# A change to a kernel

A Trainium2 kernel in raw Bass. Each change is traced through the code before it is run; then its result is given, and at the end why.

## The inputs

From the reference program:

~~~python
D_MODEL = 1024
BATCH = 1
SEQ = 256
DEPTH = 4
CTX_LEN = 256
GRID_W = 64
N_MIXERS = 3
EPS = 1e-6
NA_HEADS = 16
NA_HEAD_DIM = D_MODEL // NA_HEADS
NA_KH = 8
NA_KW = 16
NA_SCALE = NA_HEAD_DIM ** -0.5
RET_HEADS = 4
RET_QK_DIM = D_MODEL // RET_HEADS
RET_V_DIM = 2 * D_MODEL // RET_HEADS
RET_CHUNK = 128
ROPE_BASE = 10000.0
CONV_WIDTH = 31
FFN_HIDDEN = 2816
FFN_CONV_WIDTH = 3
N_NA_LAYERS = (DEPTH + 2) // 3
N_RET_LAYERS = (DEPTH + 1) // 3
N_CONV_LAYERS = DEPTH // 3
kernel_name = 'hybrid_na_retnet_conformer_dit'
F32 = jnp.float32
_drawn_inputs = setup_inputs
def setup_inputs(seed: int = 0) -> dict:
    key = jax.random.key(seed)
    ks = iter(jax.random.split(key, 48))
    D = D_MODEL
    def nrm(shape, scale):
        return jax.random.normal(next(ks), shape, F32) * scale
    base_logit = jnp.log(jnp.power(2.0, 5.0 + jnp.arange(RET_HEADS, dtype=F32)) - 1.0)
    return {
        'x': nrm((BATCH, SEQ, D), 1.0),
        'c': nrm((BATCH, D), 1.0),
        'ctx': nrm((BATCH, CTX_LEN, D), 1.0),
        'c_ctx': nrm((D,), 1.0),
        'ada_w': nrm((DEPTH, D, 6 * D), D ** -0.5),
        'ada_b': nrm((DEPTH, 6 * D), 0.02),
        'norm_mix': 1.0 + nrm((DEPTH, D), 0.1),
        'norm_ffn': 1.0 + nrm((DEPTH, D), 0.1),
        'na_w_qkv': nrm((N_NA_LAYERS, D, 3 * D), D ** -0.5),
        'na_w_o': nrm((N_NA_LAYERS, D, D), D ** -0.5),
        'na_q_gain': 1.0 + nrm((N_NA_LAYERS, NA_HEAD_DIM), 0.1),
        'na_k_gain': 1.0 + nrm((N_NA_LAYERS, NA_HEAD_DIM), 0.1),
        'na_rpb': nrm((N_NA_LAYERS, NA_HEADS, 2 * NA_KH - 1, 2 * NA_KW - 1), 0.1),
        'ret_w_q': nrm((N_RET_LAYERS, D, RET_HEADS * RET_QK_DIM), D ** -0.5),
        'ret_w_k': nrm((N_RET_LAYERS, D, RET_HEADS * RET_QK_DIM), D ** -0.5),
        'ret_w_v': nrm((N_RET_LAYERS, D, RET_HEADS * RET_V_DIM), D ** -0.5),
        'ret_w_g': nrm((N_RET_LAYERS, D, RET_HEADS * RET_V_DIM), D ** -0.5),
        'ret_w_o': nrm((N_RET_LAYERS, RET_HEADS * RET_V_DIM, D), (RET_HEADS * RET_V_DIM) ** -0.5),
        'ret_gn_gain': 1.0 + nrm((N_RET_LAYERS, RET_HEADS * RET_V_DIM), 0.1),
        'ret_decay_logit': base_logit + nrm((N_RET_LAYERS, 2, RET_HEADS), 0.1),
        'cv_w_pw1': nrm((N_CONV_LAYERS, D, 2 * D), D ** -0.5),
        'cv_b_pw1': nrm((N_CONV_LAYERS, 2 * D), 0.02),
        'cv_w_dw': nrm((N_CONV_LAYERS, CONV_WIDTH, D), CONV_WIDTH ** -0.5),
        'cv_b_dw': nrm((N_CONV_LAYERS, D), 0.02),
        'cv_ln_g': 1.0 + nrm((N_CONV_LAYERS, D), 0.1),
        'cv_ln_b': nrm((N_CONV_LAYERS, D), 0.02),
        'cv_w_pw2': nrm((N_CONV_LAYERS, D, D), D ** -0.5),
        'cv_b_pw2': nrm((N_CONV_LAYERS, D), 0.02),
        'ffn_w_up': nrm((DEPTH, D, 2 * FFN_HIDDEN), D ** -0.5),
        'ffn_w_dw': nrm((DEPTH, FFN_CONV_WIDTH, FFN_HIDDEN), FFN_CONV_WIDTH ** -0.5),
        'ffn_b_dw': nrm((DEPTH, FFN_HIDDEN), 0.02),
        'ffn_w_down': nrm((DEPTH, FFN_HIDDEN, D), FFN_HIDDEN ** -0.5),
    }
def setup_inputs(seed=0):
    import zlib
    import numpy as np
    out = dict(_drawn_inputs(seed))
    spreads = {}
    factors = {'na_q_gain': 4.091,
     'na_k_gain': 4.361,
     'na_rpb': 8.0,
     'cv_b_pw1': 8.0,
     'cv_b_dw': 8.0,
     'cv_ln_b': 8.0,
     'cv_b_pw2': 6.909,
     'ffn_b_dw': 3.375}
    for name, (base, spread) in spreads.items():
        noise = np.random.default_rng([zlib.crc32(name.encode()), seed]).standard_normal(out[name].shape)
        drawn = base * np.exp(spread * noise) if base else spread * noise
        out[name] = __import__('jax').numpy.asarray(drawn.astype(out[name].dtype))
    for name, factor in factors.items():
        out[name] = (out[name] * factor).astype(out[name].dtype)
    return out
~~~

## The kernel

This version passes the check below. Parts that the changes do not touch are left out, as marked.

~~~python
from contextlib import ExitStack
import numpy as np
import concourse.bass as bass
from concourse import mybir
F32 = mybir.dt.float32
F32R = mybir.dt.float32r
ALU = mybir.AluOpType
ACT = mybir.ActivationFunctionType
AX = mybir.AxisListType.X
P = 128
D = 1024
C = D // P
CTX = 256
SEQ = 256
T = CTX + SEQ
TB = T // P
# ... lines 17 to 19 left out
ALL = slice(0, T)
# ... lines 21 to 36 left out
FFN_H = 2816
FC = FFN_H // P
DOWN = (8, 8, 6)
SLOTS = 4
# ... lines 41 to 46 stand in the diff
        self.first, self.per, self.i = first, per, i
        self.slot = first % SLOTS
        self.n = first + per * i
        self.lap = first // SLOTS + (per // SLOTS) * i
    def ahead(self, k):
        return Step(self.first + k, self.per, self.i)
def plan():
    group, tile, ready = 0, 0, 0
    layers = []
    for layer in range(DEPTH):
        p = {"mix": group, "mix_tile": tile, "mix_ready": ready}
# ... lines 58 to 84 left out
        p["up_tile"] = tile
# ... lines 86 to 89 left out
    return layers, group
def bodies(engine, count, unroll=False):
    if unroll:
        yield from range(count)
# ... lines 94 to 99 stand in the diff
    ctx = ExitStack()
    with ctx:
        def sb(name, shape, dt=F32):
            return ctx.enter_context(nc.sbuf_tensor(name, shape, dt))
        def sem(name):
            return ctx.enter_context(nc.semaphore(name))
        X = sb("X", [P, C, T])
        Hhi = sb("Hhi", [P, C, T], F32R)
        Hlo = sb("Hlo", [P, C, T], F32R)
        Whi = sb("Whi", [P, SLOTS, GROUP], F32R)
        with nc.sbuf_tensor("raw", [P, SLOTS, GROUP], F32) as raw:
            pass
        Wlo = sb("Wlo", [P, SLOTS, GROUP], F32R)
        hb = sb("hb", [P, 2, T])
# ... lines 114 to 119 stand in the diff
        scale = sb("scale", [P, 2, C, 2])
        cfull = sb("cfull", [P, C, 2])
# ... lines 122 to 135 left out
        one = sb("one", [P, P])
# ... lines 137 to 146 left out
        def region(*tensors):
            with ExitStack() as stack:
                return [stack.enter_context(nc.sbuf_tensor(n, s, dt)) for n, s, dt in tensors]
        ada_raw, = region(("ada_raw", [P, 16, GROUP], F32))
        Ghi, Glo, cv = region(("Ghi", [P, FC, T], F32R), ("Glo", [P, FC, T], F32R), ("cv", [P, 2, T], F32))
# ... lines 152 to 166 left out
        U, odd, pooled, prods, Wc, glu_s, zeros = region(
            ("U", [P, 2, T], F32), ("odd", [P, 2, T], F32), ("pooled", [P, 2, T], F32), ("prods", [P, 4, T], F32),
            ("Wc", [P, C, T], F32), ("glu_s", [P, 2, T], F32), ("zeros", [P, T], F32))
        bank = [ctx.enter_context(nc.psum_tensor(f"bank{b}", [P, 512], F32)) for b in range(8)]
# ... lines 171 to 173 left out
        x_loaded = sem("x_loaded")
        hi_split = sem("hi_split")
        lo_split = sem("lo_split")
        weights_used = sem("weights_used")
        tile_free = sem("tile_free")
# ... lines 179 to 181 left out
        ada_rows_made = sem("ada_rows_made")
        rows_copied = sem("rows_copied")
# ... lines 184 to 189 stand in the diff
        norm_scaled = sem("norm_scaled")
        h_hi = sem("h_hi")
        h_ready = sem("h_ready")
# ... lines 193 to 228 left out
        tap_done = sem("tap_done")
        tap_made = sem("tap_made")
        tap_cleared = sem("tap_cleared")
# ... lines 232 to 245 left out
        FREE0 = 4
        SCORED0 = 8
        mid = CONV_W // 2
# ... lines 249 to 257 stand in the diff
                  (rope, cos_sin), (decay, logit), (gn_gain, gn), (cv_bias, cvb), (cv_filter, cvf),
                  (ffn_filter, fff), (ones, one), (head_ones, one_head), (identity, ident), (pick, picker)]
# ... lines 260 to 262 left out
        def _(sp):
# ... lines 264 to 268 left out
            with sp.Fori(1, n_groups // SLOTS) as lap:
                for s in range(SLOTS):
                    sp.wait_ge(weights_used, SLOTS * lap + (s - SLOTS + 1))
                    sp.dma_start(raw[:, s, :], weights[SLOTS * lap + s, :, :]).then_inc(raw_loaded[s], 16)
            last = layers[-1]
            sp.wait_ge(tile_free, FREE0 + last["down_tile"] + C)
            sp.dma_start(out, X[:, :, XT]).then_inc(out_stored, 16)
            sp.wait_ge(out_stored, 16)
        @block.gpsimd
        def _(pool):
            g = nc.gpsimd
            def clear_total(r, tok):
                if r:
# ... lines 282 to 288 stand in the diff
                g.tensor_tensor(total[:, tok], total[:, tok], square[:, c_static % 2, tok], ALU.add)\
# ... lines 290 to 299 stand in the diff
                pool.wait_ge(norm_summed, r + 1)
                for par in range(2):
                    for a in range(6):
                        src = bass.AP(rpb.tensor, j * NA_HEADS * RPB_H * RPB_W + (a + 5 - par) * RPB_W - 48,
                                      [[1, GRID_W], [RPB_H * RPB_W, NA_HEADS], [1, GRID_W]])
                        dst = rel_in[:, :, :].rearrange("p (h a) k -> p h a k", a=6)
                        g.dma_start(dst[64 * par:64 * par + 64, :, a, :], src).then_inc(rel_loaded, 16)
# ... lines 307 to 312 left out
                pool.wait_ge(tile_free, FREE0 + layers[layer]["mix_tile"] + 24)
# ... lines 314 to 316 left out
                for i in bodies(pool, C):
                    for par in range(2):
                        pool.wait_ge(scored, SCORED0 + u0 - n_units + n_units // 2 * (par + 1) + n_units * i)
                        half = slice(64 * par, 64 * par + 64)
                        g.tensor_copy(Qz[half, par, tok], QK[half, i, tok]).then_inc(q_staged, 1)
                pool.wait_ge(q_staged, 2 * C * (j + 1))
# ... lines 323 to 329 stand in the diff
                if layer % 3 == 0:
                    pairs_staged(layer)
                    out_tile = p["mix_tile"] + 24
                elif layer % 3 == 1:
                    def add(dst, a0, b0):
                        return g.tensor_tensor(dst, decay_t[:, 0, a0:a0 + CTX], decay_t[:, 1, b0:b0 + CTX], ALU.add)
                    for h in range(RET_HEADS):
# ... lines 337 to 348 left out
                        add(A[2][:, 0:CTX], P, 3 * P).then_inc(mask_made, 1)
# ... lines 350 to 355 stand in the diff
                        for k in range(2):
# ... lines 357 to 369 left out
                    out_tile = p["mix_tile"] + 16
# ... lines 371 to 374 left out
        def _(pe):
            t = nc.tensor
            def three(dst, st, w, hi, lo, start, stop):
                t.matmul(dst, Whi[:, st.slot, w], hi, start=start, stop=False)
                t.matmul(dst, Whi[:, st.slot, w], lo, start=False, stop=False)
                return t.matmul(dst, Wlo[:, st.slot, w], hi, start=False, stop=stop)
            def three_moving(dst, st, w, hi, lo, start, stop):
                t.matmul(dst, hi, Whi[:, st.slot, w], start=start, stop=False)
                t.matmul(dst, lo, Whi[:, st.slot, w], start=False, stop=False)
                return t.matmul(dst, hi, Wlo[:, st.slot, w], start=False, stop=stop)
            def tile(index, static, groups, hi, lo, tok, ready=None):
                pe.wait_ge(tile_free, index + 1)
                dst, k, count = bank[static % 4], 0, sum(n for _, n in groups)
                for st, n in groups:
                    pe.wait_ge(lo_split, st.n + 1)
                    for q in range(n):
                        if ready:
                            pe.wait_ge(ready[0], ready[1] + k + 1)
                        last = three(dst[:, tok], st, slice(P * q, P * q + P), hi[:, k, tok], lo[:, k, tok],
# ... lines 394 to 407 stand in the diff
                    pe.wait_ge(raw_loaded[st.slot], 16 * (st.lap + 1))
                    for q in range(2):
                        k = 2 * quarter + q
                        last = t.matmul(bank[b][0:2, :], csilu[:, k, :], raw[:, st.slot, 512 * q:512 * q + 512],
                                        start=k == 0, stop=k == C - 1)
                    last.then_inc(weights_used, 1)
            def ada_cols(index, n_rows=4):
                pe.wait_ge(rows_copied, index + 1)
                for q in range(4):
                    last = t.matmul(bank[7][:, 2 * q:2 * q + 2], rows[0:n_rows, P * q:P * q + P],
# ... lines 418 to 445 stand in the diff
                per = p["qk_per"]
                qk0 = 2 * C * j
                a0 = 4
                def head_sum(k_static, k, tok):
# ... lines 450 to 472 stand in the diff
                units = [(par, b) for par in range(2) for b in blocks]
                pe.wait_ge(tile_free, FREE0 + p["mix_tile"] + 24)
# ... lines 475 to 521 left out
                for c in range(C):
                    if c >= 4:
                        pe.wait_ge(h_ready, p["o_ready"] + c - 3)
# ... lines 525 to 529 left out
                pe.wait_ge(h_ready, p["o_ready"] + C)
                for i in bodies(pe, 2):
                    for m in range(4):
                        st = Step(p["o"] + per // 4 * m, per, i)
                        if layer == 0:
                            for q in range(2):
                                ada(st.ahead(q), 2 * (m % 2) + q)
                            st = st.ahead(2)
                        tile(p["mix_tile"] + 24 + m + 4 * i, m, [(st, C)], Hhi, Hlo, tok)
# ... lines 539 to 549 stand in the diff
                    if h:
                        pe.wait_ge(weighted, 3 * h)
                    for kb in range(TB):
                        dst = bank[kb][:, :] if kb < 2 else bank[2][:, CTX * (kb - 2):CTX * (kb - 1)]
# ... lines 554 to 557 left out
                def mix_values(h):
                    pe.wait_ge(weighted, 3 * h + 3)
                    for b in range(TB):
                        if h:
                            pe.wait_ge(gn_done, TB * (h - 1) + b + 1)
# ... lines 563 to 574 left out
                pe.wait_ge(gn_done, TB * RET_HEADS)
# ... lines 576 to 584 left out
                        tile(p["mix_tile"] + 32 + m + 4 * i, m, [(Step(p["g"] + m, 4, i), C)], Hhi, Hlo, ALL)
                pe.wait_ge(tile_free, FREE0 + p["mix_tile"] + 48)
                for i in bodies(pe, 2):
                    for m in range(4):
                        tile(p["mix_tile"] + 48 + m + 4 * i, m,
# ... lines 590 to 601 stand in the diff
                ada_cols(index + C, 2)
                ada_cols(index + C + 1, 2)
                for c in range(C):
                    pe.wait_ge(tap_done, TAP_FREE + TAP_STEPS * (c + 1))
                    last = t.matmul(bank[4][:, :], one[:, :], Wc[:, c, :], start=c == 0, stop=c == C - 1)
                last.then_inc(ln_stat, 1)
                for c in range(C):
# ... lines 609 to 618 stand in the diff
                per = p["up_per"]
                r = 2 * layer + 1
                if last_layer:
# ... lines 622 to 635 stand in the diff
                for i in bodies(pe, 2, last_layer):
                    for m in range(4):
# ... lines 638 to 668 left out
        def _(act):
# ... lines 670 to 672 left out
                a.activation(Whi[:, st.slot, :], raw[:, st.slot, :], ACT.Copy).then_inc(hi_split, 1)
            def split(st):
# ... lines 675 to 683 stand in the diff
                if gap is not None:
                    act.wait_ge(weights_used, gap + 4)
# ... lines 686 to 695 left out
            def na(layer, p):
# ... lines 697 to 702 left out
                    a.activation(na_root[:, k_static % 4, tok], bank[4 + k_static % 2][:, tok], ACT.Sqrt,
                                 bias=eps[:, :], scale=1.0 / NA_HD).then_inc(qk_root, 1)
# ... lines 705 to 720 stand in the diff
                for i in bodies(act, 2):
                    for quarter in range(4):
                        split(Step(p["v"] + quarter, 4, i))
# ... lines 724 to 756 left out
                for c in range(C):
                    act.wait_ge(o_turned, C * j + c + 1)
                    a.activation(Hhi[:, c, tok], bank[c % 4][:, tok], ACT.Copy).then_inc(h_hi, 1)
# ... lines 760 to 763 left out
            def retention(p):
# ... lines 765 to 777 left out
                for h in range(RET_HEADS):
                    if h + 1 < RET_HEADS:
                        decays(h + 1)
                    act.wait_ge(gn_stat, 2 * TB * (h + 1))
# ... lines 782 to 786 left out
                for i in bodies(act, 4):
                    for m in range(4):
                        st = Step(p["g"] + m, 4, i)
                        act.wait_ge(weights_used, st.n + 1)
# ... lines 791 to 806 left out
                        act.wait_ge(tile_free, FREE0 + p["mix_tile"] + 2 * k + 1 + 4 * i)
# ... lines 808 to 857 left out
                        act.wait_ge(tile_free, FREE0 + p["up_tile"] + m + 1 + 4 * i)
# ... lines 859 to 907 left out
        def _(dve):
            v = nc.vector
            def split_group(st):
                dve.wait_ge(hi_split, st.n + 1)
                v.tensor_tensor(Wlo[:, st.slot, :], raw[:, st.slot, :], Whi[:, st.slot, :].bitcast(F32), ALU.subtract)\
                    .then_inc(lo_split, 1)
            def split(st):
                st = st.ahead(LEAD)
                if not isinstance(st.n, int) or st.n < n_groups:
                    split_group(st)
            def ada_rows(st, b=6, n_rows=4):
                dve.wait_ge(weights_used, st.n + 1)
                v.tensor_copy(rows[0:n_rows, :], bank[b][0:n_rows, :]).then_inc(rows_copied, 1)
            def ada_store(index, layer, s):
                dve.wait_ge(cols_made, index + 1)
# ... lines 923 to 926 left out
            def norm_apply(layer, part, between={}):
                tok = norm_tokens(layer, part)
                r = 2 * layer + part
                if layer == 0:
                    dve.wait_ge(mod_ready, 12 if part else 4)
# ... lines 932 to 937 left out
                v.reciprocal(rstd[:, tok], root[:, tok]).then_inc(norm_rstd, 1)
                dve.wait_ge(norm_rstd, r + 1)
                ready = layers[layer]["ffn_ready" if part else "mix_ready"]
                def low(c):
                    dve.wait_ge(h_hi, ready + c + 1)
# ... lines 943 to 946 left out
                    last.then_inc(h_ready, 1)
                for c in range(C):
                    if c >= 2:
                        dve.wait_ge(h_ready, ready + c - 1)
# ... lines 951 to 959 left out
            def residual(layer, part, src, m, tok, bias=None):
# ... lines 961 to 963 left out
                last.then_inc(tile_free, 1)
            def projected(layer, first, stride, per, tok, unroll=False):
                part = 1 if stride == 3 else 0
                for i in bodies(dve, 2, unroll):
                    for m in range(4):
                        st = Step(first + stride * m, per, i)
                        for q in range(stride - 1):
                            split(st.ahead(q))
                        dve.wait_ge(weights_used, st.ahead(stride - 1).n + 1)
# ... lines 973 to 986 stand in the diff
                per = p["qk_per"]
                qk0 = 2 * C * j
                for part, tok in ((0, XT if last_layer else ALL), (1, ALL)):
                    def normed(m, k, tok):
                        dve.wait_ge(qk_root, qk0 + k + 1)
                        v.reciprocal(na_root[:, m, tok], na_root[:, m, tok]).then_inc(qk_rstd, 1)
                        dve.wait_ge(qk_rstd, qk0 + k + 1)
# ... lines 994 to 1009 stand in the diff
                            s = 4 + 2 * part + i
                            ada_store(s, 0, s)
                        normed(3, 8 * part + 3 + 4 * i, tok)
# ... lines 1013 to 1051 left out
                for c in range(C):
                    dve.wait_ge(h_hi, p["o_ready"] + c + 1)
                    v.tensor_tensor(Hlo[:, c, tok], bank[c % 4][:, tok], Hhi[:, c, tok].bitcast(F32), ALU.subtract)\
                        .then_inc(h_ready, 1)
                if layer:
                    projected(layer, p["o"], 1, 4, tok)
                else:
                    for i in bodies(dve, 2):
                        for m in range(4):
# ... lines 1061 to 1065 left out
                            dve.wait_ge(weights_used, st.ahead(2).n + 1)
# ... lines 1067 to 1071 left out
            def retention(p):
                cos, sin = cos_sin[:, 0, :], cos_sin[:, 1, :]
                for i in bodies(dve, 4):
                    for k in range(2):
                        split(Step(p["mix"] + 2 * k, 4, i))
                        st = Step(p["mix"] + 2 * k + 1, 4, i)
                        dve.wait_ge(weights_used, st.n + 1)
# ... lines 1079 to 1083 left out
                        v.tensor_copy(QKr[:, j, CT], first[:, CT]).then_inc(tile_free, 1)
                        v.tensor_tensor(rope_t[:, 2, :], second[:, XT], sin, ALU.mult)
                        v.tensor_tensor(rope_t[:, 3, :], second[:, XT], cos, ALU.mult)
                        v.tensor_copy(QKr[:, j + 1, CT], second[:, CT]).then_inc(tile_free, 1)
                        dve.wait_ge(tile_free, FREE0 + p["mix_tile"] + 2 * k + 2 + 4 * i)
# ... lines 1089 to 1123 left out
            def conv(p):
# ... lines 1125 to 1127 left out
                index = ADA_SLICES * 3 + 1
                def chunk(i, k, last):
# ... lines 1130 to 1134 left out
                        dve.wait_ge(tile_free, FREE0 + p["mix_tile"] + 2 * k + 1 + 4 * i)
                        dve.sem_inc(tile_free, 1)
                        ada_store(index + c, 3, 2 + c)
                        dve.sem_inc(lo_split, 8 if last else 4)
# ... lines 1139 to 1182 left out
                v.reciprocal(rstd[:, :], root[:, :]).then_inc(ln_mean, 1)
                dve.wait_ge(ln_mean, 3)
                def low(c):
                    dve.wait_ge(h_hi, p["o_ready"] + c + 1)
                    v.tensor_tensor(Hlo[:, c, :], hb[:, c % 2, :], Hhi[:, c, :].bitcast(F32), ALU.subtract)\
                        .then_inc(h_ready, 1)
                for c in range(C):
                    if c >= 2:
                        dve.wait_ge(h_ready, p["o_ready"] + c - 1)
# ... lines 1192 to 1195 left out
                for i in bodies(dve, 2):
                    for m in range(4):
                        st = Step(p["o"] + m, 4, i)
                        c = m + 4 * i
                        dve.wait_ge(weights_used, st.n + 1)
                        dve.wait_ge(tile_free, FREE0 + p["mix_tile"] + 16 + c - 1)
# ... lines 1202 to 1206 left out
            def ffn(layer, p):
# ... lines 1208 to 1211 left out
                for i in bodies(dve, FC // 2):
                    for m in range(4):
# ... lines 1214 to 1225 stand in the diff
                            f = fff[:, layer, bass.ds(j, 1), :]
                            dve.wait_ge(g_ready, FC * layer + k + 1 + 2 * i)
                            v.tensor_scalar(c3, u3, f[:, 0, 1:2], f[:, 0, 3:4], ALU.mult, ALU.add).then_inc(ffn_tap, 1)
                            dve.wait_ge(ffn_tap, 2 * FC * layer + 2 * k + 1 + 4 * i)
                            v.scalar_tensor_tensor(c3[:, :, 1:], u3[:, :, :-1], f[:, 0, 0:1], c3[:, :, 1:],
                                                   ALU.mult, ALU.add).then_inc(ffn_tap, 1)
                            dve.wait_ge(ffn_tap, 2 * FC * layer + 2 * k + 2 + 4 * i)
                            v.scalar_tensor_tensor(c3[:, :, :-1], u3[:, :, 1:], f[:, 0, 2:3], c3[:, :, :-1],
                                                   ALU.mult, ALU.add).then_inc(tile_free, 1)
                            split(st)
                        else:
                            dve.wait_ge(gelu_done, FC * layer + k + 1 + 2 * i)
                            v.tensor_tensor(cv[:, k, tok], cv[:, k, tok], bank[m][:, tok], ALU.mult)\
                                .then_inc(tile_free, 1)
                            split(st)
                            dve.wait_ge(g_hi, FC * layer + k + 1 + 2 * i)
# ... lines 1242 to 1246 left out
            dve.sem_inc(tile_free, FREE0)
# ... lines 1248 to 1268 left out
            for layer, p in enumerate(layers):
                if layer % 3 == 2:
                    first = p["first_ada"]
                    split_group(Step(first + 3))
                    norm_apply(layer, 0, {
                        0: lambda: dve.sem_inc(lo_split, 4),
# ... lines 1275 to 1293 left out
def _tile_groups(w, order=None):
    k, n = w.shape[0] // P, w.shape[1] // P
    tiles = w.reshape(k, P, n, P).transpose(2, 1, 0, 3)
    return tiles[order] if order is not None else tiles
def _whole(w, order=None):
    return _tile_groups(w, order).reshape(-1, P, GROUP)
# ... lines 1300 to 1305 stand in the diff
    for layer in range(DEPTH):
        j = layer // 3
        if layer % 3 == 0:
            qkv = a["na_w_qkv"][j]
# ... lines 1310 to 1317 stand in the diff
            o = a["ret_w_o"][j].reshape(2, D, D)
            o = np.stack([_whole(o[0]), _whole(o[1])], axis=1).reshape(-1, P, GROUP)
            parts += [_whole(a["ret_w_q"][j]), _whole(a["ret_w_k"][j]),
                      _slices(a["ret_w_v"][j]).reshape(-1, P, GROUP), _whole(a["ret_w_g"][j]), o]
        else:
            pw = _whole(a["cv_w_pw1"][j]).reshape(2, C, P, GROUP).transpose(1, 0, 2, 3)
            pw = np.concatenate([ada[layer + 1][2:2 + C], pw], axis=1)
            parts += [ada[layer + 1][1], pw.reshape(-1, P, GROUP),
                      ada[layer + 1][2 + C:].reshape(-1, P, GROUP), _whole(a["cv_w_pw2"][j])]
        up = _whole(a["ffn_w_up"][layer]).reshape(2, FC, P, GROUP).transpose(1, 0, 2, 3).reshape(-1, P, GROUP)
# ... lines 1328 to 1335 stand in the diff
        parts.append(down.reshape(C, P, 3, GROUP).transpose(0, 2, 1, 3).reshape(-1, P, GROUP))
    return np.concatenate(parts)
# ... lines 1338 to 1340 left out
def _constants():
# ... lines 1342 to 1352 left out
    ahead, back = u - P - p, p + 3 * P - u
    dist = np.stack([np.where(ahead >= 0, ahead, FAR), np.where(back >= 0, back, FAR)], axis=1).astype(np.float32)
    head = np.arange(P) // NA_HD
    return {
# ... lines 1357 to 1360 left out
        "pick": np.tile(np.eye(2, dtype=np.float32), (2, 1)),
    }
def kernel(**inputs):
# ... lines 1364 to 1367 left out
    arrays = {
# ... lines 1369 to 1374 left out
        "na_gain": np.tile(np.stack([a["na_q_gain"], a["na_k_gain"]], axis=1), (1, 1, 2)).transpose(2, 0, 1),
# ... lines 1376 to 1394 left out
~~~

## The check

Each version is built for the chip and then run in the instruction-level simulator with its race detector on. The run must end, and the outputs must be finite and agree with the reference within bounds. A version can fail by a data race, a semaphore race, a deadlock, NaN or inf, wrong values, a read of memory that it has not written, or a refusal by the build. The simulator fills memory that was never written with NaN and refuses most reads of bytes that still belong to an earlier tile.

## Change 1, to the kernel above

~~~diff
--- before.py
+++ after.py
@@ -41,6 +41,7 @@
 LEAD = 3
 GROUP = 8 * P
 ADA_SLICES = 6 * D // 512
+TILE_AT, ADA_AT = (0, 2, 5, 7), (1, 3, 4, 6)
 FAR = 1e30
 class Step:
     def __init__(self, first, per=0, i=0):
@@ -94,6 +95,11 @@
     else:
         with engine.Fori(0, count) as i:
             yield i
+def peeled(engine, count):
+    yield 0, True
+    if count > 1:
+        with engine.Fori(1, count) as i:
+            yield i, False
 def build(nc, x, ada_first, weights, ada_in, ada_bias, gain, na_gain, rpb, na_mask, rope, decay, dist, gn_gain,
           cv_bias, cv_filter, ffn_filter, ones, head_ones, identity, pick, out):
     layers, n_groups = plan()
@@ -114,6 +120,7 @@
         total = sb("total", [P, T])
         square = sb("square", [P, 2, T])
         root = sb("root", [P, T])
+        last_square = root
         rstd = sb("rstd", [P, T])
         rows = sb("rows", [4, 512])
         mod = sb("mod", [P, 2, 6 * C, 2])
@@ -184,6 +191,7 @@
         cols_made = sem("cols_made")
         mod_ready = sem("mod_ready")
         sum_step = sem("sum_step")
+        last_squared = sem("last_squared")
         norm_summed = sem("norm_summed")
         norm_root = sem("norm_root")
         norm_rstd = sem("norm_rstd")
@@ -249,9 +257,13 @@
         order = [mid] + [k for k in range(CONV_W) if k != mid]
         taps, pool_taps = order[:CONV_W - POOL_TAPS], order[CONV_W - POOL_TAPS:]
         TAP_STEPS = len(taps) + 2
+        SUM_STEPS = 1 + 2 * (C - 1)
         TAP_FREE = TAP_STEPS + 1
         def norm_tokens(layer, part):
             return XT if layer == DEPTH - 1 and part == 1 else ALL
+        def residual_end(r):
+            p = layers[r // 2]
+            return p["up_tile"] if r % 2 else p["mix_tile"]
         def halves(tok):
             return ((1, XT),) if tok == XT else ((0, CT), (1, XT))
         CONSTS = [(ada_bias, bias_ada), (gain, gains), (na_gain, qk_gain), (na_mask, mask),
@@ -282,7 +294,7 @@
                     pool.wait_ge(norm_summed, r)
                 g.memset(total[:, tok], 0.0).then_inc(sum_step, 1)
             def add_square(r, c, c_static, tok):
-                first = r * (1 + 2 * C) + 1
+                first = r * SUM_STEPS + 1
                 g.tensor_tensor(square[:, c_static % 2, tok], X[:, c, tok], X[:, c, tok], ALU.mult)\
                     .then_inc(sum_step, 1)
                 pool.wait_ge(sum_step, first + 2 * c + 1)
@@ -290,10 +302,9 @@
                     .then_inc(sum_step, 1)
             def after_residual(r, tile0, tok):
                 clear_total(r, tok)
-                for i in bodies(pool, 2):
-                    for m in range(4):
-                        pool.wait_ge(tile_free, FREE0 + tile0 + 1 + m + 4 * i)
-                        add_square(r, 4 * i + m, m, tok)
+                for c in range(C - 1):
+                    pool.wait_ge(tile_free, FREE0 + tile0 + 1 + c)
+                    add_square(r, c, c, tok)
             def pairs_staged(layer):
                 j = layer // 3
                 r = 2 * layer
@@ -323,7 +334,7 @@
             g.memset(eps[:, :], EPS).then_inc(c_ready, 1)
             pool.wait_ge(x_loaded, 16)
             clear_total(0, ALL)
-            for c in range(C):
+            for c in range(C - 1):
                 add_square(0, c, c, ALL)
             for layer, p in enumerate(layers):
                 r = 2 * layer
@@ -350,6 +361,7 @@
                         add(A[2][:, CTX:T], 0, 2 * P).then_inc(mask_made, 1)
                     out_tile = p["mix_tile"] + 48
                 else:
+                    pool.wait_ge(norm_summed, r + 1)
                     g.memset(zeros[:, :], 0.0).then_inc(tap_cleared, 1)
                     pool.wait_ge(tap_cleared, 1)
                     for i in bodies(pool, 4):
@@ -394,14 +406,25 @@
                                      k == 0, k == count - 1)
                         k += 1
                     last.then_inc(weights_used, 1)
-            def ada(st, quarter):
+            def two_tiles(index, steps, tok, ready, counts=(1, 1)):
+                pe.wait_ge(tile_free, index + 2)
+                pe.wait_ge(lo_split, steps[1].n + 1)
+                for k in range(C):
+                    pe.wait_ge(h_ready, ready + k + 1)
+                    for m in range(2):
+                        last = three(bank[m][:, tok], steps[m], slice(P * k, P * k + P), Hhi[:, k, tok],
+                                     Hlo[:, k, tok], k == 0, k == C - 1)
+                        if k == C - 1:
+                            last.then_inc(weights_used, counts[m])
+            def ada(st, quarter, used=True):
                 pe.wait_ge(lo_split, st.n + 1)
                 for q in range(2):
                     k = 2 * quarter + q
                     w = slice(512 * q, 512 * q + 512)
                     t.matmul(bank[6][0:4, :], cparts[:, k, :], Whi[:, st.slot, w], start=k == 0, stop=False)
                     last = t.matmul(bank[6][0:4, :], cparts[:, k, :], Wlo[:, st.slot, w], start=False, stop=k == C - 1)
-                last.then_inc(weights_used, 1)
+                if used:
+                    last.then_inc(weights_used, 1)
             def ada_raw_slice(first, per, i, b):
                 for quarter in range(4):
                     st = Step(first + quarter, per, i)
@@ -418,28 +441,35 @@
                                     picker[0:n_rows, :], start=True, stop=True)
                 last.then_inc(cols_made, 1)
             def norm_sum(r, tok):
-                pe.wait_ge(sum_step, (r + 1) * (1 + 2 * C))
-                t.matmul(bank[4][:, tok], one[:, :], total[:, tok], start=True, stop=True).then_inc(norm_summed, 1)
+                pe.wait_ge(sum_step, (r + 1) * SUM_STEPS)
+                t.matmul(bank[4][:, tok], one[:, :], total[:, tok], start=True, stop=False)
+                pe.wait_ge(last_squared, r + 1)
+                t.matmul(bank[4][:, tok], one[:, :], last_square[:, tok], start=False, stop=True)\
+                    .then_inc(norm_summed, 1)
             def gap_slice(first, r, tok, index):
                 for quarter in range(4):
                     ada(Step(first + quarter), quarter)
                     if quarter == 1:
                         norm_sum(r, tok)
                 ada_cols(index)
-            def tokens_major(first, per, count, tile0, V_slices):
-                for i in bodies(pe, count):
-                    for b in range(TB):
-                        pe.wait_ge(tile_free, tile0 + b + 1 + TB * i)
-                    for quarter in range(4):
-                        st = Step(first + quarter, per, i)
-                        pe.wait_ge(lo_split, st.n + 1)
-                        for q in range(2):
-                            k = 2 * quarter + q
-                            for b in range(TB):
-                                tk = slice(P * b, P * b + P)
-                                last = three_moving(bank[b][:, :], st, slice(512 * q, 512 * q + 512),
-                                                    Hhi[:, k, tk], Hlo[:, k, tk], k == 0, k == C - 1)
-                        last.then_inc(weights_used, 1)
+            def tokens_major(first, count, tile0):
+                for i, peeled_off in peeled(pe, count // 2):
+                    for y in range(2):
+                        for b in range(TB):
+                            if not peeled_off:
+                                pe.wait_ge(tile_free, tile0 + b + 1 + TB * (y - 1) + 2 * TB * i)
+                            elif y == 0:
+                                pe.wait_ge(tile_free, tile0 + b + 1)
+                        for quarter in range(4):
+                            st = Step(first + 4 * y + quarter, 8, i)
+                            pe.wait_ge(lo_split, st.n + 1)
+                            for q in range(2):
+                                k = 2 * quarter + q
+                                for b in range(TB):
+                                    tk = slice(P * b, P * b + P)
+                                    last = three_moving(bank[4 * y + b][:, :], st, slice(512 * q, 512 * q + 512),
+                                                        Hhi[:, k, tk], Hlo[:, k, tk], k == 0, k == C - 1)
+                            last.then_inc(weights_used, 1)
             def na(layer, p):
                 j = layer // 3
                 last_layer = layer == DEPTH - 1
@@ -450,23 +480,30 @@
                     pe.wait_ge(qk_squared, qk0 + k + 1)
                     t.matmul(bank[4 + k_static % 2][:, tok], one_head[:, :], na_sq[:, k_static % 2, tok],
                              start=True, stop=True).then_inc(qk_summed, 1)
-                stride = per // 4
                 for part, tok in ((0, XT if last_layer else ALL), (1, ALL)):
-                    for i in bodies(pe, 2):
+                    for i, first in peeled(pe, 2):
+                        start = p["mix"] + 2 * per * part
+                        steps = [Step(start + (TILE_AT[m] if per == 8 else m), per, i) for m in range(4)]
+                        ada_steps = [Step(start + ADA_AT[m], per, i) for m in range(4)]
+                        together = first and part == 0
+                        if together:
+                            if per == 8:
+                                ada(ada_steps[0], 0, used=False)
+                            two_tiles(p["mix_tile"], steps[:2], tok, p["mix_ready"], (1, per // 4))
                         for m in range(4):
                             k = 8 * part + m + 4 * i
-                            st = Step(p["mix"] + 2 * per * part + stride * m, per, i)
-                            if layer == 0:
-                                ada(st, m)
-                                st = st.ahead(1)
-                            tile(p["mix_tile"] + k, m, [(st, C)], Hhi, Hlo, tok,
-                                 (h_ready, p["mix_ready"]) if m == 0 else None)
+                            if per == 8 and m >= 2:
+                                ada(ada_steps[m], m)
+                            if not (together and m < 2):
+                                tile(p["mix_tile"] + k, m, [(steps[m], C)], Hhi, Hlo, tok)
+                            if per == 8 and m < 2 and not (together and m == 0):
+                                ada(ada_steps[m], m)
                             if m:
                                 head_sum(m - 1, k - 1, tok)
                         if layer == 0:
                             ada_cols(a0 + 2 * part + i)
                         head_sum(3, 8 * part + 3 + 4 * i, tok)
-                tokens_major(p["v"], 4, 2, p["mix_tile"] + 16, None)
+                tokens_major(p["v"], 2, p["mix_tile"] + 16)
                 n_units = 4 if last_layer else 8
                 u0 = 0 if layer == 0 else 8 * C
                 blocks = (2, 3) if last_layer else (0, 1, 2, 3)
@@ -539,11 +576,12 @@
                         if layer == 0 and m % 2:
                             ada_cols(8 + m // 2 + 2 * i)
             def retention(p):
-                for i in bodies(pe, 4):
-                    for m in range(4):
-                        tile(p["mix_tile"] + m + 4 * i, m, [(Step(p["mix"] + m, 4, i), C)], Hhi, Hlo, ALL,
-                             (h_ready, p["mix_ready"]) if m == 0 else None)
-                tokens_major(p["v"], 4, 4, p["mix_tile"] + 16, None)
+                for i, first in peeled(pe, 4):
+                    if first:
+                        two_tiles(p["mix_tile"], [Step(p["mix"] + m) for m in range(2)], ALL, p["mix_ready"])
+                    for m in range(2 if first else 0, 4):
+                        tile(p["mix_tile"] + m + 4 * i, m, [(Step(p["mix"] + m, 4, i), C)], Hhi, Hlo, ALL)
+                tokens_major(p["v"], 4, p["mix_tile"] + 16)
                 pe.wait_ge(tile_free, FREE0 + p["mix_tile"] + 32)
                 pe.wait_ge(rope_step, 17)
                 def scores(h):
@@ -590,12 +628,15 @@
                              [(Step(p["o"] + 2 * m, 8, i), 8), (Step(p["o"] + 2 * m + 1, 8, i), 8)], Yhi, Ylo, ALL)
             def conv(p):
                 index = ADA_SLICES * 3 + 1
-                for i in bodies(pe, 4):
+                for i, first in peeled(pe, 4):
                     for k in range(2):
                         ada_raw_slice(p["mix"] + 6 * k, 12, i, 6)
-                        for m in (2 * k, 2 * k + 1):
-                            tile(p["mix_tile"] + m + 4 * i, m, [(Step(p["mix"] + 6 * k + 4 + m % 2, 12, i), C)],
-                                 Hhi, Hlo, ALL, (h_ready, p["mix_ready"]) if m == 0 else None)
+                        steps = [Step(p["mix"] + 6 * k + 4 + m, 12, i) for m in range(2)]
+                        if first and k == 0:
+                            two_tiles(p["mix_tile"], steps, ALL, p["mix_ready"])
+                        else:
+                            for m in range(2):
+                                tile(p["mix_tile"] + 2 * k + m + 4 * i, 2 * k + m, [(steps[m], C)], Hhi, Hlo, ALL)
                         ada_cols(index + k + 2 * i, 2)
                 ada_raw_slice(p["last_ada"], 0, 0, 6)
                 ada_raw_slice(p["last_ada"] + 4, 0, 0, 5)
@@ -609,10 +650,11 @@
                     pe.wait_ge(ln_square, c + 1)
                     t.matmul(bank[5][:, :], one[:, :], square[:, c % 2, :], start=c == 0, stop=c == C - 1)\
                         .then_inc(ln_used, 1)
-                for i in bodies(pe, 2):
-                    for m in range(4):
-                        tile(p["mix_tile"] + 16 + m + 4 * i, m, [(Step(p["o"] + m, 4, i), C)], Hhi, Hlo, ALL,
-                             (h_ready, p["o_ready"]) if m == 0 else None)
+                for i, first in peeled(pe, 2):
+                    if first:
+                        two_tiles(p["mix_tile"] + 16, [Step(p["o"] + m) for m in range(2)], ALL, p["o_ready"])
+                    for m in range(2 if first else 0, 4):
+                        tile(p["mix_tile"] + 16 + m + 4 * i, m, [(Step(p["o"] + m, 4, i), C)], Hhi, Hlo, ALL)
             def ffn(layer, p):
                 last_layer = layer == DEPTH - 1
                 tok = XT if last_layer else ALL
@@ -622,14 +664,20 @@
                     norm_sum(r, tok)
                 else:
                     gap_slice(p["ada"], r, tok, p["ada_index"])
-                for i in bodies(pe, FC // 2):
+                for i, first in peeled(pe, FC // 2):
+                    steps = [Step(p["up"] + (TILE_AT[m] if per == 8 else m), per, i) for m in range(4)]
+                    ada_steps = [Step(p["up"] + ADA_AT[m], per, i) for m in range(4)]
+                    if first:
+                        if per == 8:
+                            ada(ada_steps[0], 0, used=False)
+                        two_tiles(p["up_tile"], steps[:2], tok, p["ffn_ready"], (1, per // 4))
                     for m in range(4):
-                        s = p["up"] + (2 * m if per == 8 else m)
-                        if per == 8:
-                            ada(Step(s, per, i), m)
-                            s += 1
-                        tile(p["up_tile"] + m + 4 * i, m, [(Step(s, per, i), C)], Hhi, Hlo, tok,
-                             (h_ready, p["ffn_ready"]) if m == 0 else None)
+                        if per == 8 and m >= 2:
+                            ada(ada_steps[m], m)
+                        if not (first and m < 2):
+                            tile(p["up_tile"] + m + 4 * i, m, [(steps[m], C)], Hhi, Hlo, tok)
+                        if per == 8 and m < 2 and not (first and m == 0):
+                            ada(ada_steps[m], m)
                     if per == 8:
                         ada_cols(ADA_SLICES * (layer + 1) + 1 + i)
                 per = 4 * len(DOWN)
@@ -675,9 +723,16 @@
                 st = st.ahead(LEAD)
                 if not isinstance(st.n, int) or st.n < n_groups:
                     split_group(st)
+            def square_last(r, tok):
+                if r:
+                    act.wait_ge(tile_free, FREE0 + residual_end(r))
+                else:
+                    act.wait_ge(x_loaded, 16)
+                a.activation(last_square[:, tok], X[:, C - 1, tok], ACT.Square).then_inc(last_squared, 1)
             def norm_apply(layer, part, gap=None, between={}):
                 tok = norm_tokens(layer, part)
                 r = 2 * layer + part
+                square_last(r, tok)
                 act.wait_ge(norm_summed, r + 1)
                 a.activation(root[:, tok], bank[4][:, tok], ACT.Sqrt, bias=eps[:, :], scale=1.0 / D)\
                     .then_inc(norm_root, 1)
@@ -705,16 +760,14 @@
                 a.preload_act_table(ACT.Sqrt)
                 for part, tok in ((0, XT if last_layer else ALL), (1, ALL)):
                     for i in bodies(act, 2):
-                        stride = per // 4
+                        start = p["mix"] + 2 * per * part
                         for m in range(4):
                             k = 8 * part + m + 4 * i
-                            st = Step(p["mix"] + 2 * per * part + stride * m, per, i)
-                            if stride == 2:
-                                split(st)
-                                st = st.ahead(1)
-                            act.wait_ge(weights_used, st.n + 1)
+                            if per == 8:
+                                split(Step(start + 2 * m, per, i))
+                            act.wait_ge(weights_used, Step(start + (TILE_AT[m] if per == 8 else m), per, i).n + 1)
                             a.activation(na_sq[:, m % 2, tok], bank[m][:, tok], ACT.Square).then_inc(qk_squared, 1)
-                            split(st)
+                            split(Step(start + (2 * m + 1 if per == 8 else m), per, i))
                             if m:
                                 root_of(m - 1, k - 1, tok)
                         root_of(3, 8 * part + 3 + 4 * i, tok)
@@ -973,14 +1026,14 @@
                         residual(layer, part, bank[m], m + 4 * i, tok)
                         split(st.ahead(stride - 1))
             def tokens_major(first, count, dst):
-                for i in bodies(dve, count):
-                    for quarter in range(3):
-                        split(Step(first + quarter, 4, i))
-                    st = Step(first + 3, 4, i)
-                    dve.wait_ge(weights_used, st.n + 1)
-                    for b in range(TB):
-                        v.tensor_copy(dst[:, b, bass.ts(i, 512)], bank[b][:, :]).then_inc(tile_free, 1)
-                    split(st)
+                for i in bodies(dve, count // 2):
+                    for y in range(2):
+                        for quarter in range(4):
+                            split(Step(first + 4 * y + quarter, 8, i))
+                        dve.wait_ge(weights_used, Step(first + 4 * y + 3, 8, i).n + 1)
+                        for b in range(TB):
+                            v.tensor_copy(dst[:, b, bass.ts(2 * i + y, 512)], bank[4 * y + b][:, :])\
+                                .then_inc(tile_free, 1)
             def na(layer, p):
                 j = layer // 3
                 last_layer = layer == DEPTH - 1
@@ -994,16 +1047,14 @@
                         v.scalar_tensor_tensor(QK[:, k, tok], bank[m][:, tok], qk_gain[:, j, part:part + 1],
                                                na_root[:, m, tok], ALU.mult, ALU.mult).then_inc(tile_free, 1)
                     for i in bodies(dve, 2):
-                        stride = per // 4
+                        start = p["mix"] + 2 * per * part
                         for m in range(4):
                             k = 8 * part + m + 4 * i
-                            st = Step(p["mix"] + 2 * per * part + stride * m, per, i)
-                            if stride == 2:
+                            if per == 8:
                                 if m == 3:
-                                    ada_rows(st)
-                                split(st)
-                                st = st.ahead(1)
-                            split(st)
+                                    ada_rows(Step(start + ADA_AT[3], per, i))
+                                split(Step(start + 2 * m, per, i))
+                            split(Step(start + (2 * m + 1 if per == 8 else m), per, i))
                             if m:
                                 normed(m - 1, k - 1, tok)
                         if layer == 0:
@@ -1214,12 +1265,12 @@
                         s = p["up"] + (2 * m if per == 8 else m)
                         if per == 8:
                             if m == 3:
-                                ada_rows(Step(s, per, i))
+                                ada_rows(Step(p["up"] + ADA_AT[3], per, i))
                             split(Step(s, per, i))
                             s += 1
                         st = Step(s, per, i)
                         k, j = m // 2, m // 2 + 2 * i
-                        dve.wait_ge(weights_used, st.n + 1)
+                        dve.wait_ge(weights_used, Step(p["up"] + (TILE_AT[m] if per == 8 else m), per, i).n + 1)
                         if m % 2 == 0:
                             u3 = bank[m][:, :].rearrange("p (s n) -> p s n", s=2)[:, s0:2, :]
                             c3 = cv[:, k, :].rearrange("p (s n) -> p s n", s=2)[:, s0:2, :]
@@ -1300,6 +1351,11 @@
 def _slices(w):
     n = w.shape[1] // 512
     return w.reshape(4, 2, P, n, 512).transpose(3, 0, 2, 1, 4).reshape(n, 4, P, GROUP)
+def _with_slices(tiles, slices):
+    out = np.empty((len(slices), 8, P, GROUP), tiles.dtype)
+    out[:, list(TILE_AT)] = tiles.reshape(-1, 4, P, GROUP)
+    out[:, list(ADA_AT)] = slices
+    return out.reshape(-1, P, GROUP)
 def _stream(a):
     ada = [_slices(a["ada_w"][layer]) for layer in range(DEPTH)]
     parts = []
@@ -1310,8 +1366,8 @@
             qk = _whole(qkv[:, :2 * D])
             o = _whole(a["na_w_o"][j])
             if layer == 0:
-                with_qk, with_o = ada[0][4:8].reshape(2 * C, 1, P, GROUP), ada[0][8:12].reshape(C, 2, P, GROUP)
-                qk = np.concatenate([with_qk, qk[:, None]], axis=1).reshape(-1, P, GROUP)
+                with_o = ada[0][8:12].reshape(C, 2, P, GROUP)
+                qk = _with_slices(qk, ada[0][4:8])
                 o = np.concatenate([with_o, o[:, None]], axis=1).reshape(-1, P, GROUP)
             parts += [qk, _slices(qkv[:, 2 * D:]).reshape(-1, P, GROUP), o]
         elif layer % 3 == 1:
@@ -1328,8 +1384,7 @@
         if layer < DEPTH - 1:
             parts.append(ada[layer + 1][0])
             if layer % 3 < 2:
-                rest = ada[layer + 1][1:].reshape(-1, P, GROUP)
-                up = np.stack([rest, up], axis=1).reshape(-1, P, GROUP)
+                up = _with_slices(up, ada[layer + 1][1:])
         parts.append(up)
         down = _tile_groups(a["ffn_w_down"][layer])
         down = np.pad(down, ((0, 0), (0, 0), (0, 24 - FC), (0, 0)))
~~~

### Trace

1. The hunks, in diff order.
- `TILE_AT`/`ADA_AT` place four tiles and four ada groups within each 8-group run of weights.
- `peeled` runs trip 0 statically and the rest in a `Fori`.
- `last_square = root` is an alias. `last_squared` is a new semaphore. `SUM_STEPS` = 15.
- `residual_end` gives a tile count.
- Pool squares channels 0..6 only. Conv gains a `norm_summed` wait before `zeros`.
- PE gets `two_tiles` (banks 0 and 1), `ada(used=)`, a two-matmul `norm_sum` in bank 4, and `tokens_major` over banks 0-7.
- `na`, `retention`, `conv` and `ffn` on PE use these.
- ACT gets `square_last` and new `weights_used` indices in `na`.
- DVE gets a new `tokens_major` and new indices in `na` and `ffn`.
- The host gets `_with_slices`.

2. Pool sum counts. For norm r the memset brings `sum_step` to 15r+1. Square c brings it to 15r+2+2c, and the add waits `first + 2 * c + 1` = 15r+2+2c. The last add (c=6) ends at 15r+15, which is what PE waits for: `(r + 1) * SUM_STEPS`. Add c-1 is covered by the wait of add c. The counts agree.

3. Channel 7. ACT waits `FREE0 + residual_end(r)`. Even r gives this layer's `mix_tile`, the end of the previous down tiles; odd r gives `up_tile`, the end of the output tiles. DVE's residual does `last.then_inc(tile_free, 1)`, so X[:,7] is final. For r=0 the wait is `x_loaded` 16, the one Pool uses. Sum of squares = channels 0..6 via `total` plus channel 7 via the same ones matrix: the same value.

4. Is `root` overwritten while needed? Within a norm, Square writes it, PE reads it, `norm_summed` rises, ACT waits `norm_summed, r + 1`, and Sqrt overwrites it. DVE's `reciprocal(rstd, root)` follows. The next Square waits for residual increments issued by DVE after that reciprocal and after its `norm_rstd` wait. The layer-norm `root` in conv is read under `ln_mean` 3, before the conv output residual. The alias is ordered.

5. Bank 4 in `norm_sum`: start=True, stop=False, a wait, then start=False. Could something else open a group in bank 4 between them? PE issues nothing in between; ada's open group is in bank 6. The Trainium skill's PSUM page says a `first_mm` clears bits only in its own bank, so the open sums survive one another. The wait for `last_squared` needs ACT, which needs the residuals, which need down or output tiles that PE has already issued. No cycle.

6. Dropping the eighth Pool wait. Pool can now run while the last down tile still reads `Ghi`/`Glo`. Conv's `zeros` comes from an overlaying `region`; the new `pool.wait_ge(norm_summed, r + 1)` closes it, since that count follows PE's down matmuls. NA's `rel_in` DMA stands behind `norm_summed, r + 1` too. Retention's mask writes come after left-out lines 337-348, so their wait cannot be checked; they take `decay_t`, whose producer is not shown.

7. Order of the 8-group run, by groups 0..7. First trip: ada on 1 (no increment), tiles on 0 and 2, then ada 3, ada 4, tile 5, ada 6, tile 7. `weights_used` goes +1 at tile 0's last matmul, +2 at tile 1's, then one each: 1, 3, 4, 5, 6, 7, 8. Group 1 is consumed before the +2 on the same in-order PE. Later trips run tile 0, ada 1, tile 2, ada 3, ada 4, tile 5, ada 6, tile 7: consecutive. A count is never ahead of its group. The overview page of the skill gives compute increments as 1, while the programming rule reads "can increment by 1"; `dve.sem_inc(lo_split, 4)` shows larger steps on an engine semaphore, though not on a matmul. A small doubt stays.

8. Deadlock in that run? `LEAD` = 3 gives groups 0-2 split beforehand, enough for ada 1 and tiles 0, 2. A split of n+3 needs raw reloaded, hence `weights_used` >= n.
- ACT m=0: split(0) gives group 3; waits 1; split(1) gives group 4, needing 1.
- m=1: split(2) needs 2 (PE reaches 2 or 3 without it), waits 3, split(3) needs 3.
- m=2: split(4) needs 4, supplied by ada 3, whose group split(0) made.
- m=3: split(6) needs 6, supplied by tile 5, from split(2). Tile 7 needs group 7, from split(4).
- DVE `ada_rows` at m=3 waits 7: ada 6 needs split(3), issued at m=1.

Head sums and `normed(m - 1)` lag one tile and depend only on earlier steps. The `ffn` order on DVE, with split(2m+1) after the taps, supplies ada 4 from split(1) and tile 5 from split(2). No cycle.

9. `two_tiles` waits `index + 2`: bank 1's previous tile index-3 is freed at FREE0+index-2 = index+2. Correct. `h_ready` waits run 1..8 past `ready`. In per-4 layers it needs groups 0 and 1, already split by `LEAD`. In conv it needs `mix`+6 of `lo_split`; the splits of those two groups are in left-out lines, so whether one waits on the first tile is not visible.

10. `tokens_major` on PE. Retention, i=1, y=0, b=0: wait tile0+1-4+8 = tile0+5 = FREE0+tile0+1, the copy of slice 0 from bank 0. y=1, b=3: tile0+12 = FREE0+tile0+8, slice 1's last copy. Correct. NA has count//2 = 1, so only the peeled trip.

11. Peeled y=1 has no wait for banks 4-7. y=0 ends at tile0+4 = FREE0+tile0, so all Q/K tiles are normalized. Each followed `qk_root`, ACT's read of bank 4 or 5. Bank 6 was copied before `rows_copied`, on which PE's `ada_cols` waited. Bank 7 is read by `ada_store`, which DVE issues before `normed(3)`, whose increment PE awaits; the Trainium skill's PSUM page calls VectorE's queue strict FIFO, and `normed` also waits on its own `qk_rstd` after it. In retention the norm's bank 4 read precedes `h_ready`. Afterwards both consumers wait `mix_tile` + 24 or + 32 before reusing the banks.

12. DVE `tokens_major` issues four splits before waiting for quarter 3. The fourth makes group 6 of the run and needs `weights_used` past quarter 2 only, which PE reaches alone. Copies go to columns 2i+y, 512 wide: 0..1 for NA, 0..3 for retention. PE and DVE banks agree: `bank[4 * y + b]`.

13. Host: Q/K is 16 tiles, reshaped (4,4) with `ada[0][4:8]`; up is 44 tiles, (11,4) with 11 slices. Slice quarter m sits at `ADA_AT[m]`, which PE and `ada_rows` use. Matching.

14. Weighing. No printed line shows a fault. The riskiest new access is PE writing banks 4-7 in the peeled y=1 pass; it is closed by `pe.wait_ge(tile_free, tile0 + b + 1)` at b=3. Residual risk lies in the unseen retention mask wait, a data race if absent, and in the unseen conv splits. The forecast is a pass.

Verdict before the run: it passes the check (chance of passing: 77 in 100).

### Result

The version passed the check.

## Why change 1 passed

A near version failed with a data race:

~~~text
RaceCondition: Single-core race (core 0)
WRITE(pooled) without proper synchronization with prior op READ(Ghi) which is PE instruction #6757, but this WRITE is only synchronized with PE instructions through #6742.
Prior Instruction I-4585 :  PE Matmult out=[dt.float32@bank3_set:[[512, 128], [1, 512]]] in=[dt.float32r@Ghi_set+2048:[[11264, 128], [1, 512]], dt.float32r@Wlo_set+1536:[[4096, 128], [1, 128]]] start_tensor_calc=False stop_tensor_calc=False tile_size=(128, 128) tile_position=(0, 0) 
[cut]
~~~

From that version to this one:

~~~diff
--- before.py
+++ after.py
@@ -362,4 +362,5 @@
                     out_tile = p["mix_tile"] + 48
                 else:
+                    pool.wait_ge(norm_summed, r + 1)
                     g.memset(zeros[:, :], 0.0).then_inc(tap_cleared, 1)
                     pool.wait_ge(tap_cleared, 1)
~~~

The place most likely to break is memory sharing in conv. `zeros` and `pooled` come from a `region` laid over memory that `Ghi` also uses; the message shows the overlap with `pooled`. Previously `after_residual` waited up to `FREE0 + tile0 + 8`, which covered all eight down tiles, so Pool could not enter conv while PE still read `Ghi`. The loop is now `range(C - 1)` and stops at `FREE0 + tile0 + 7`.

The near version lacked `pool.wait_ge(norm_summed, r + 1)`. Its message pairs `WRITE(pooled)` with PE #6757, a read of `Ghi` into bank3, with Pool ordered only through #6742. Read as element offsets, `Ghi_set+2048` is k=4 and `Wlo_set+1536` is slot 1, q=4. That is the fifth product's `Wlo` matmul, the 15th of a tile; 6757 − 6742 is also 15. The read is therefore likely in the last down tile, with the sync ending at the tile before it.

The added wait closes this. `norm_summed` rises on a PE matmul issued after the down tiles, and the Trainium skill's TensorE page says matmuls complete in program order. The deciding rule comes from code and message: a compute instruction that overwrites shared bytes must be synchronized with the earlier reads of them by other engines. The chip itself was not run.

The trace in hindsight. The forecast was right. Step 6 decided it: it saw that dropping the eighth Pool wait lets Pool run "while the last down tile still reads `Ghi`/`Glo`", and closed conv with the new `norm_summed` wait. The near version's message confirms exactly that hazard. Step 6 left retention's mask writes open and step 9 left conv's splits open, both on left-out lines; the pass settles these for the simulator only. Step 7's doubt about a `weights_used` increment of 2 on a matmul is settled by the build and run, not for the chip. Step 14 named banks 4-7 as the riskiest access, although step 6 held the point where a near version failed.

To carry over. When a change shortens a loop of waits on one engine, list every later write of that engine into memory shared with what the dropped wait covered, and find for each a wait that follows the last reader.
